# A change to a kernel

A Trainium2 kernel in Tile. Each change is traced through the code before it is run; then its result is given, and at the end why.

## The inputs

From the reference program:

~~~python
D_MODEL = 2048
BATCH = 1
SEQ = 256
DEPTH = 1
HEAD_DIM = 128
A_HEADS = 4
MOBA_BLOCK = 256
MOBA_TOPK = 3
MOBA_Q_CHUNK = 64
B_HEADS = 4
FOX_Q_BLOCK = 128
CONV_CH = 512
CONV_WIDTH = 31
D_Q_HEADS = 8
D_KV_HEADS = 2
D_HEAD_DIM = 64
WINDOW = 128
N_BUCKETS = 32
MAX_DISTANCE = 1024
N_BIAS_HEADS = A_HEADS + D_Q_HEADS
N_BRANCHES = 4
D_FF = -(-8 * D_MODEL // (3 * 256)) * 256
RMS_EPS = 1e-6
LN_EPS = 1e-5
A_W = A_HEADS * HEAD_DIM
B_W = B_HEADS * HEAD_DIM
D_QW = D_Q_HEADS * D_HEAD_DIM
D_KVW = D_KV_HEADS * D_HEAD_DIM
IN_SPLITS = (A_W, A_W, A_W, B_W, B_W, B_W, B_HEADS, 2 * CONV_CH, D_QW, D_KVW, D_KVW, N_BRANCHES * D_MODEL)
IN_OFFSETS = tuple(int(v) for v in np.cumsum(IN_SPLITS)[:-1])
IN_W = int(sum(IN_SPLITS))
kernel_name = 'hybrid_gated_moba_fox_conformer_swa'
_drawn_inputs = setup_inputs
def setup_inputs(seed: int = 0) -> dict:
    key = jax.random.key(seed)
    ks = jax.random.split(key, 24)
    d = D_MODEL
    return {
        'x': _normal(ks[0], (BATCH, SEQ, d), 1.0),
        'c': _normal(ks[1], (BATCH, d), 1.0),
        'rel_bias': _normal(ks[2], (N_BUCKETS, N_BIAS_HEADS), 0.5),
        'w_mod': _normal(ks[3], (DEPTH, d, 6 * d), 0.5 * d ** -0.5),
        'b_mod': _normal(ks[4], (DEPTH, 6 * d), 0.02),
        'mix_norm_pre': 1.0 + _normal(ks[5], (DEPTH, d), 0.05),
        'mix_norm_post': 1.0 + _normal(ks[6], (DEPTH, d), 0.05),
        'w_in': _normal(ks[7], (DEPTH, d, IN_W), d ** -0.5),
        'fox_bias': jax.random.uniform(ks[8], (DEPTH, B_HEADS), jnp.float32, minval=1.0, maxval=4.0),
        'conv_w': _normal(ks[9], (DEPTH, CONV_WIDTH, CONV_CH), CONV_WIDTH ** -0.5),
        'conv_b': _normal(ks[10], (DEPTH, CONV_CH), 0.02),
        'conv_ln_g': 1.0 + _normal(ks[11], (DEPTH, CONV_CH), 0.05),
        'conv_ln_b': _normal(ks[12], (DEPTH, CONV_CH), 0.02),
        'sinks': _normal(ks[13], (DEPTH, D_Q_HEADS), 1.0),
        'w_branch_a': _normal(ks[14], (DEPTH, A_W, d), A_W ** -0.5),
        'w_branch_b': _normal(ks[15], (DEPTH, B_W, d), B_W ** -0.5),
        'w_branch_c': _normal(ks[16], (DEPTH, CONV_CH, d), CONV_CH ** -0.5),
        'w_branch_d': _normal(ks[17], (DEPTH, D_QW, d), D_QW ** -0.5),
        'w_out': _normal(ks[18], (DEPTH, d, d), d ** -0.5),
        'ffn_norm_pre': 1.0 + _normal(ks[19], (DEPTH, d), 0.05),
        'ffn_norm_post': 1.0 + _normal(ks[20], (DEPTH, d), 0.05),
        'w_ffn_gate': _normal(ks[21], (DEPTH, d, D_FF), d ** -0.5),
        'w_ffn_up': _normal(ks[22], (DEPTH, d, D_FF), d ** -0.5),
        'w_ffn_down': _normal(ks[23], (DEPTH, D_FF, d), D_FF ** -0.5),
    }
def setup_inputs(seed=0):
    import zlib
    import numpy as np
    out = dict(_drawn_inputs(seed))
    spreads = {}
    factors = {'mix_norm_pre': 3.018,
     'mix_norm_post': 3.629,
     'conv_b': 7.81,
     'conv_ln_g': 5.115,
     'conv_ln_b': 27.658,
     'sinks': 22.089,
     'ffn_norm_pre': 2.962,
     'ffn_norm_post': 4.12}
    for name, (base, spread) in spreads.items():
        noise = np.random.default_rng([zlib.crc32(name.encode()), seed]).standard_normal(out[name].shape)
        drawn = base * np.exp(spread * noise) if base else spread * noise
        out[name] = __import__('jax').numpy.asarray(drawn.astype(out[name].dtype))
    for name, factor in factors.items():
        out[name] = (out[name] * factor).astype(out[name].dtype)
    return out
~~~

## The kernel

This version passes the check below. Parts that the changes do not touch are left out, as marked.

~~~python
from contextlib import ExitStack
import numpy as np
import concourse.bass as bass
import concourse.bacc as bacc
import concourse.tile as tile
from concourse import mybir
from concourse.bass_utils import run_bass_kernel_spmd
F32 = mybir.dt.float32
F32R = mybir.dt.float32r
AF = mybir.ActivationFunctionType
ALU = mybir.AluOpType
PSUM = bass.MemoryType.PSUM
DRAM = bass.MemoryType.DRAM
P = 128
T = 256
D = 2048
KD = D // P
FF = 5632
KF = FF // P
NF = FF // 512
RMS_EPS = 1e-6
LN_EPS = 1e-5
TAPS = 31
NEG = -3.0e38
NRAW = 4
NSPLIT = 5
NSLOT = 30
STAGES = ((0, 1), (1, 3), (3, 6), (6, 10), (10, 16))
EARLY_GATES = 5
LAG = 2
LEAD = 2
HOP = 3
POOLS = (2,3,0,0,0)
LEADS = (0, 0, 0, 0, 0)
HEADS = (1, 1, 1, 1, 1)
MAXBG = 2
BUDGET = 1.0
CUT = 0
F_FIRST = 4
F_EARLY = 14
POOL_BACK = 28
POOL_EVERY = 2
ORDER = (2, 0, 1, 3)
PROJ = ("cg", "ca", "dkv", "aq", "ak", "av", "bq", "bk", "bv", "dq")
def _tiles(w):
    k, n = w.shape
    return np.ascontiguousarray(w.reshape(k // P, P, n // 512, 512).transpose(2, 1, 0, 3))
def _cols(v):
    return np.ascontiguousarray(v.reshape(-1, P).T)
def layout(i):
    w_in = np.asarray(i["w_in"])[0]
    off = np.cumsum([0, 512, 512, 512, 512, 512, 512, 4, 1024, 512, 128, 128])
    aq, ak, av, bq, bk, bv, bf, cu, dq, dk, dv, gl = off.tolist()
    hp = np.concatenate([np.concatenate([np.arange(64) + 64 * c, np.arange(64) + 64 * (c + 4)]) for c in range(4)])
    a = {}
    starts = {"cg": cu + 512, "ca": cu, "aq": aq, "ak": ak, "av": av, "bq": bq, "bk": bk, "bv": bv}
    mats = []
    for n in PROJ:
        if n == "dkv":
            continue
        cols = dq + hp if n == "dq" else np.arange(starts[n], starts[n] + 512)
        mats.append(w_in[:, cols])
    for b in ORDER:
        for j in range(4):
            s = gl + 2048 * b + 512 * j
            mats.append(w_in[:, s:s + 512])
    a["w_in"] = np.ascontiguousarray(np.stack(mats).reshape(25, KD, P, 512).transpose(0, 2, 1, 3))
    kv = np.concatenate([np.arange(dk, dk + 128), np.arange(dv, dv + 128), np.arange(bf, bf + 4)])
    a["w_kv"] = np.ascontiguousarray(w_in[:, kv].reshape(KD, P, 260).transpose(1, 0, 2))
    br = [np.asarray(i["w_branch_" + n])[0] for n in "abc"] + [np.asarray(i["w_branch_d"])[0][hp]]
    a["w_br"] = np.stack([_tiles(w) for w in br])
    a["w_out"] = _tiles(np.asarray(i["w_out"])[0])
    a["w_gate"] = _tiles(np.asarray(i["w_ffn_gate"])[0])
    a["w_up"] = _tiles(np.asarray(i["w_ffn_up"])[0])
# ... lines 75 to 87 left out
    a["k_tri"] = np.triu(np.ones((P, P), f))
    a["k_sel"] = np.repeat(np.eye(4, dtype=f)[:, :, None], T, axis=2).reshape(4, 1024)
    dist = 255 - np.arange(384)
    limits = np.array([16, 21, 27, 35, 46, 59, 77, 99, 128, 166, 216])
    dd = np.maximum(dist, 0)
    bucket = np.where(dd < 16, dd, 15 + (dd[:, None] >= limits).sum(1))
    hot = np.zeros((32, 384), f)
    hot[bucket, np.arange(384)] = 1.0
# ... lines 96 to 101 left out
class Kernel:
    def __init__(self, ctx, tc, a, out):
        self.tc, self.nc, self.a, self.out = tc, tc.nc, a, out
        pool = lambda name, bufs, **k: ctx.enter_context(tc.tile_pool(name=name, bufs=bufs, **k))
# ... lines 106 to 114 left out
        self.units, self.subs = [], []
# ... lines 116 to 118 left out
    def name(self, s):
        self.count += 1
        return f"{s}_{self.count}"
    def slot(self, dt=F32):
        return self.slotp.tile([P, 1024], dt, name=self.name("slot"), tag="slot")
    def small(self):
        return self.smallp.tile([P, 512], F32, name=self.name("ps"), tag="ps")
    def stat(self, n):
        return self.statp.tile([P, n], F32, name=self.name("st"), tag="st")
    def fixed(self, n, dt=F32):
        return self.const.tile([P, n], dt, name=self.name("cst"))
    def const_in(self, key, eng=None):
        src = self.a[key]
        t = self.const.tile(list(src.shape), F32, name="in_" + key)
        (eng or self.nc.gpsimd).dma_start(t, src)
        return t
    def row_in(self, dst, src, n):
        self.nc.gpsimd.dma_start(dst, bass.AP(tensor=src.tensor, offset=src.offset, ap=[[0, P], [1, n]]))
    def unit(self, ap, nk, n):
        self.units.append({"ap": ap, "n": nk * n, "subs": 0})
        return len(self.units) - 1
    def gemm(self, w, k0, k1, n, lhs, post, tail=0, head=0, spare=0):
        state = {}
        subs = []
        for ka in range(k0, k1, 4):
            kb = min(ka + 4, k1)
            u = self.unit(w[:, ka:kb], kb - ka, n)
            for k in range(ka, kb, 2):
                subs.append(self.sub(u, k, (k - ka) * n, n, min(2, kb - k)))
        self.subs += subs
        last = len(subs) - 1
        groups = [subs[:head]] if head else []
        groups += [[x] for x in subs[head:len(subs) - tail]]
        groups += [subs[-tail:]] if tail else []
        for x in subs[:spare]:
            x["spare"] = True
        for g in groups:
            g[0]["events"] = ev = []
            order = [(0, 1)] if len(g) == 1 else [(0,), (1,)]
            for ts in order:
                for x in g:
                    ev.append(self.event(x, ts, state, k0, k1, n, lhs, post, x is subs[-1]))
    def sub(self, u, k, off, n, nk):
        self.units[u]["subs"] += 1
        return {"kind": "w", "u": u, "off": off, "n": n, "k": k, "nk": nk, "spare": False}
    def event(self, s, ts, state, k0, k1, n, lhs, post, last):
        def run():
            self.gemm_pe(s, ts, state, k0, k1, n, lhs)
            if last:
                post(state["acc"], ts)
            if 1 in ts:
                s["wh"] = s["wl"] = None
                self.ahead -= not s["spare"]
        return run
    def first_event(self, s, i, post):
        def run():
            acc = [self.small(), self.small()]
            wh, wl = (s[n].rearrange("p (k n) -> p k n", k=2)[:, i] for n in ("wh", "wl"))
            xh, xl = self.lhs_h(0)
            for t in range(2):
                for m, (x, w) in enumerate(((xh, wh), (xh, wl), (xl, wh))):
                    self.nc.tensor.matmul(acc[t], lhsT=x[:, t * P:(t + 1) * P], rhs=w, start=m == 0, stop=m == 2)
            post(acc, (0, 1))
            if i == 1:
                s["wh"] = s["wl"] = None
                self.ahead -= 1
        return run
    def gemm_pe(self, s, ts, state, k0, k1, n, lhs):
        nc = self.nc
        k = s["k"]
        if k == k0 and 0 in ts:
            state["acc"] = [self.small(), self.small()]
        acc = state["acc"]
        wh = s["wh"].rearrange("p (k n) -> p k n", k=s["nk"])
        wl = s["wl"].rearrange("p (k n) -> p k n", k=s["nk"])
        for i in range(s["nk"]):
            xh, xl = lhs(k + i)
            for t in ts:
                for m, (x, w) in enumerate(((xh, wh), (xh, wl), (xl, wh))):
                    nc.tensor.matmul(acc[t][:, :n], lhsT=x[:, t * P:(t + 1) * P], rhs=w[:, i, :],
                                     start=(k + i == k0 and m == 0), stop=(k + i == k1 - 1 and m == 2))
    def mod(self, idx, tail):
        u = self.unit(self.a["w_mod"][idx], 1, D)
        self.units[u]["subs"] = 1
        self.subs.append({"kind": "m", "u": u, "idx": idx, "tail": tail})
    def load(self, u):
        if u < len(self.units):
            d = self.units[u]
            raw = self.rawp.tile([P, 2048], F32, name=self.name("raw"), tag="raw")
            dst = raw[:, :d["n"]].rearrange("p (k n) -> p k n", k=d["ap"].shape[1])
            self.nc.sync.dma_start(dst, d["ap"])
            d["raw"], d["left"] = raw, d["subs"]
    def split(self, q):
        if q >= len(self.subs):
            return
        nc, s = self.nc, self.subs[q]
        d = self.units[s["u"]]
        raw = d["raw"]
        if s["kind"] == "m":
            nc.vector.tensor_tensor_reduce(raw, raw, self.c_act, scale=1.0, scalar=0.0, op0=ALU.mult, op1=ALU.add,
                                           accum_out=self.mcol[:, s["idx"]:s["idx"] + 1])
            if s["tail"]:
                s["tail"]()
        else:
            n = s["nk"] * s["n"]
            if s["spare"]:
                wh, wl = self.slot(F32R), self.slot(F32R)
            else:
                wh = self.splitp.tile([P, 1024], F32R, name=self.name("wh"), tag="wh")
                wl = self.splitp.tile([P, 1024], F32R, name=self.name("wl"), tag="wl")
                self.ahead += 1
            r = raw[:, s["off"]:s["off"] + n]
            nc.scalar.activation(wh[:, :n], r, AF.Copy)
            eng = nc.gpsimd if s.get("pool") else nc.vector
            eng.tensor_tensor(wl[:, :n], r, wh[:, :n].bitcast(F32), op=ALU.subtract)
            s["wh"], s["wl"] = wh[:, :n], wl[:, :n]
        d["left"] -= 1
        if d["left"] == 0:
            self.load(s["u"] + NRAW)
    def drive(self):
        for q, s in enumerate(self.subs):
            if s["kind"] == "m":
                self.fill()
                continue
            for ev in s.get("events", ()):
                self.fill()
                self.step()
                ev()
            if "post" in s:
                s["post"]()
        while self.bg or self.queue:
            self.step()
    def fill(self):
        while self.nxt < len(self.subs):
            s = self.subs[self.nxt]
            if s["kind"] == "w" and not s["spare"] and self.ahead >= NSPLIT:
                return
            self.split(self.nxt)
            self.nxt += 1
    def spawn(self, g, wait=0):
        self.bg.append([g, wait])
    def step(self):
        spent = 0.0
        while self.queue and sum(len(i) > 2 for i in self.bg) < MAXBG:
            self.bg.append([self.queue.pop(0), 0, True])
        for item in list(self.bg):
            if item[1] > 0:
                item[1] -= 1
                continue
            if spent >= BUDGET:
                continue
            try:
                item[1], cost = next(item[0])
                item[1] -= 1
                spent += cost
            except StopIteration:
                self.bg.remove(item)
    def hilo(self, hi, lo, src, scale=None):
        nc = self.nc
        if scale is None:
            nc.scalar.activation(hi, src, AF.Copy)
            nc.vector.tensor_tensor(lo, src, hi.bitcast(F32), op=ALU.subtract)
        else:
            nc.scalar.activation(hi, src, AF.Copy, scale=scale)
            nc.vector.scalar_tensor_tensor(lo, src, scale, hi.bitcast(F32), op0=ALU.mult, op1=ALU.subtract)
    def rstd(self, sums, width, eps):
        nc = self.nc
        n = sums.shape[-1]
        r = self.stat(1)
        if n > 1:
            nc.vector.reduce_sum(r, sums, axis=mybir.AxisListType.X)
        else:
            nc.vector.tensor_copy(r, sums)
        nc.vector.tensor_scalar(r, r, 1.0 / width, eps, op0=ALU.mult, op1=ALU.add)
        nc.scalar.activation(r, r, AF.Sqrt)
        o = self.stat(1)
        nc.vector.reciprocal(o, r)
        return o
    def setup(self):
        nc = self.nc
        self.c_col = self.fixed(KD)
        nc.sync.dma_start(self.c_col, self.a["c"])
        self.ident = self.const_in("k_ident", nc.sync)
        self.x = {}
        self.load_x(0)
# ... lines 304 to 308 left out
        at = 0
# ... lines 310 to 320 left out
        nc.scalar.activation(self.c_col, self.c_col, AF.Silu)
        nc.scalar.activation(self.stat(1), self.ones[:, 0:1], AF.Sqrt)
    def load_x(self, t):
        for h in range(2):
            self.x[t, h] = s = self.slot()
            self.nc.sync.dma_start(s, self.a["x"][t * P:(t + 1) * P, h * 1024:(h + 1) * 1024])
    def c_rows(self, h):
        nc = self.nc
        diag = self.hrp.tile([P, 4, P], F32, name=self.name("hr"), tag="hr")
        ps = self.small()
        for k in range(4):
            nc.vector.tensor_scalar(diag[:, k], self.ident, self.c_col[:, 4 * h + k:4 * h + k + 1], None, op0=ALU.mult)
            nc.tensor.matmul(ps[:, k * P:(k + 1) * P], lhsT=self.ones, rhs=diag[:, k], start=True, stop=True)
        return lambda: nc.vector.tensor_copy(self.c_act[:, h * 512:(h + 1) * 512], ps)
    def setup_late(self):
        nc = self.nc
# ... lines 337 to 343 left out
        nc.vector.memset(tab[:32, :13], 0.0)
        nc.gpsimd.dma_start(tab[:32, :12], self.a["rel_bias"])
        nc.gpsimd.dma_start(tab[:32, 512:896], self.a["k_hot"])
        mask = self.slot()
        nc.gpsimd.dma_start(mask[:13, :384], self.a["k_mask"])
        yield 8, 0.0
        ps = self.small()
        nc.tensor.matmul(ps[:13, :384], lhsT=tab[:32, :13], rhs=tab[:32, 512:896], start=True, stop=True)
        yield 1, 0.0
        nc.vector.tensor_tensor(mask[:13, 512:896], ps[:13, :384], mask[:13, :384], op=ALU.add)
        self.rvec = self.dramp.tile([13, 384], F32, name="rvec")
        nc.gpsimd.dma_start(self.rvec, mask[:13, 512:896])
    def bias_tile(self, h0, n):
        s = self.slot()
        v = s[:, :n * 256].rearrange("p (h k) -> p h k", h=n)
        r = self.rvec[:, :]
        self.nc.gpsimd.dma_start(v, bass.AP(tensor=r.tensor, offset=r.offset + h0 * 384, ap=[[1, P], [384, n], [1, 256]]))
        return v
    def sumsq(self, srcs):
        n = len(srcs)
        st = self.stat(n)
        for i, s in enumerate(srcs):
            junk = self.small()
            w = s.shape[-1]
            self.nc.scalar.activation(junk[:, :w], s, AF.Square, accum_out=st[:, i:i + 1])
        return st
    def x_start(self):
        nc = self.nc
        self.xnT = [None] * 4
        self.xpair = 0
        chunks = lambda t: [self.x[t, h][:, s * 512:(s + 1) * 512] for h in range(2) for s in range(2)]
        self.dr = self.slot()[:, :2 * P].rearrange("p (t q) -> p t q", t=2)
        def diag(t, st):
            nc.vector.tensor_scalar(self.dr[:, t], self.ident, self.rstd(st, D, RMS_EPS), None, op0=ALU.mult)
        copies = [self.c_rows(h) for h in range(2)]
        st = self.sumsq(chunks(0))
        copies[0]()
        copies.append(self.c_rows(2))
        copies[1]()
        copies.append(self.c_rows(3))
        copies[2]()
        copies[3]()
        diag(0, st)
        self.split(self.nxt)
        self.nxt += 1
        diag(1, self.sumsq(chunks(1)))
        self.x_pair()
        self.x_pair()
    def x_pair(self):
        nc = self.nc
        p = self.xpair
        if p == 8:
            return
        self.xpair += 1
        ps = self.small().rearrange("p (c t) -> p c t", c=2)
        for c in range(2):
            k = 2 * p + c
            for t in range(2):
                nc.tensor.matmul(ps[:, c, t * P:(t + 1) * P], lhsT=self.x[t, k // 8][:, (k % 8) * P:(k % 8 + 1) * P],
                                 rhs=self.dr[:, t], start=True, stop=True)
        if p % 2 == 0:
            self.xnT[p // 2] = self.slot().rearrange("p (c t) -> p c t", c=4)
        nc.scalar.activation(self.xnT[p // 2][:, (p % 2) * 2:(p % 2) * 2 + 2], ps, AF.Copy)
        if p % 4 == 3:
            self.x.pop((0, p // 4))
            self.x.pop((1, p // 4))
        if p == 7:
            self.dr = None
    def mod_chunk(self, n, k):
        nc = self.nc
        sh, sc = (k, KD + k) if n == "m" else (3 * KD + k, 4 * KD + k)
        A, B = getattr(self, "A_" + n)[:, k:k + 1], getattr(self, "B_" + n)[:, k:k + 1]
        v = self.stat(1)
        nc.vector.tensor_scalar(v, self.mcol[:, sc:sc + 1], self.b_mod[:, sc:sc + 1], 1.0, op0=ALU.add, op1=ALU.add)
        nc.vector.tensor_tensor(A, v, getattr(self, "norm_" + n)[:, k:k + 1], op=ALU.mult)
        nc.vector.tensor_tensor(B, self.mcol[:, sh:sh + 1], self.b_mod[:, sh:sh + 1], op=ALU.add)
        if n == "f":
            return
        if k % 4 == 0:
            self.hT.append(tuple(self.slot(F32R).rearrange("p (c t) -> p c t", c=4) for _ in range(2)))
        if k % 2:
            self.x_pair()
        hraw = self.hrp.tile([P, T], F32, name=self.name("hr"), tag="hr")
        nc.vector.tensor_scalar(hraw, self.xnT[k // 4][:, k % 4], A, B, op0=ALU.mult, op1=ALU.add)
        hi, lo = self.hT[k // 4]
        self.hilo(hi[:, k % 4], lo[:, k % 4], hraw)
        if k % 4 == 3:
            self.xnT[k // 4] = None
    def lhs_h(self, k):
        hi, lo = self.hT[k // 4]
        return hi[:, k % 4], lo[:, k % 4]
    def proj_post(self, name, n, first, last):
        def post(acc, ts):
            nc = self.nc
            gate = last and name[0] == "g"
            if first:
                self.part[name] = self.slot()[:, :2 * n].rearrange("p (t n) -> p t n", t=2)
                for t in ts:
                    nc.scalar.activation(self.part[name][:, t], acc[t][:, :n], AF.Tanh if gate else AF.Copy,
                                         scale=0.5 if gate else 1.0)
            else:
                tmp = self.slot()[:, :2 * n].rearrange("p (t n) -> p t n", t=2)
                for t in ts:
                    nc.scalar.activation(tmp[:, t], acc[t][:, :n], AF.Copy)
                nc.gpsimd.tensor_tensor(self.part[name], self.part[name], tmp, op=ALU.add)
                if gate:
                    self.spawn(self.late_tanh(self.part[name]), HOP)
            if last:
                self.done_proj(name)
        return post
    def late_tanh(self, v):
        self.nc.scalar.activation(v, v, AF.Tanh, scale=0.5)
        yield 1, 0.0
    def done_proj(self, name):
        self.ready.add(name)
        for key, need, fn in self.waiting[:]:
            if need <= self.ready:
                self.waiting.remove((key, need, fn))
                self.queue.append(fn())
    def conv(self):
        nc = self.nc
        g, a = self.part.pop("cg"), self.part.pop("ca")
        nc.scalar.activation(g, g, AF.Tanh, scale=0.5)
        yield 1, 0.0
# ... lines 468 to 499 left out
        ps = self.small()
# ... lines 501 to 510 left out
        ps = self.small()
# ... lines 512 to 524 left out
        hi, lo = (self.slot(F32R).rearrange("p (c t) -> p c t", c=4) for _ in range(2))
# ... lines 526 to 529 left out
    def flip(self, v):
        step, size = v.ap[-1]
        return bass.AP(tensor=v.tensor, offset=v.offset + (size - 1) * step, ap=list(v.ap)[:-1] + [[-step, size]])
    def feature_major(self, src, n, scale, flip=False):
        nc = self.nc
        dst = self.slot()[:, :n * T].rearrange("p (c t) -> p c t", c=n)
# ... lines 536 to 549 left out
    def softmax_probs(self, heads, logits, bias, sink):
        nc = self.nc
        res = {}
        for t in (1, 0):
            L = 256 if t else 128
# ... lines 555 to 598 left out
        ps = self.small().rearrange("p (h q) -> p h q", h=4)
# ... lines 600 to 605 left out
    def values(self, ps, h, vsrc, c0, n, pt, b):
        nc = self.nc
        pt0, pt1 = pt
        v = lambda s: vsrc[:, s, c0:c0 + n]
        nc.tensor.matmul(ps[b:b + n, :P], lhsT=v(0), rhs=pt0[:, h, :P], start=True, stop=True)
        nc.tensor.matmul(ps[b:b + n, P:], lhsT=v(0), rhs=pt0[:, h, P:], start=True, stop=False)
        nc.tensor.matmul(ps[b:b + n, P:], lhsT=v(1), rhs=pt1[:, h], start=False, stop=True)
    def branch_out(self, i, emit):
        hi, lo = (self.slot(F32R).rearrange("p (c t) -> p c t", c=4) for _ in range(2))
        for c0 in (0, 2):
            ps = self.small().rearrange("p (c t) -> p c t", c=2)
            for c in range(2):
                emit(ps[:, c], c0 + c)
            yield 1, 0.0
            self.hilo(hi[:, c0:c0 + 2], lo[:, c0:c0 + 2], ps)
            yield 1, 0.6
        yield HOP, 0.0
        self.branch[i] = (hi, lo)
    def attn_a(self):
        nc = self.nc
        bias = self.bias_tile(0, 4)
        qT = yield from self.feature_major(self.part.pop("aq"), 4, P ** -0.5, True)
        kT = yield from self.feature_major(self.part.pop("ak"), 4, 1.0)
        def logits(ps, h, t, L):
            nc.tensor.matmul(ps, lhsT=qT[:, h, t * P:(t + 1) * P], rhs=kT[:, h, :L], start=True, stop=True)
        pt = yield from self.softmax_probs(4, logits, lambda h: bias[:, h], None)
        v = self.part.pop("av")
        yield from self.branch_out(0, lambda ps, h: self.values(ps, h, v, h * P, P, pt, 0))
# ... lines 634 to 643 left out
        nc.scalar.activation(u, u, AF.Exp, scale=-1.0)
        nc.scalar.activation(w, u, AF.Ln, bias=1.0)
# ... lines 646 to 653 left out
        bias = self.bias_tile(12, 1)
        yield HOP, 0.8
        ps = self.small()
# ... lines 657 to 666 left out
        def logits(ps, h, t, L):
            nc.tensor.matmul(ps, lhsT=qT[:, h, t * P:(t + 1) * P], rhs=kT[:, h, :L], start=True, stop=False)
            nc.tensor.matmul(ps, lhsT=sel[:, h, :P], rhs=neg[:, :L], start=False, stop=False)
            nc.tensor.matmul(ps, lhsT=cum[:, t * P:(t + 1) * P], rhs=sel[:, h, :L], start=False, stop=True)
# ... lines 671 to 682 left out
            def logits(ps, h, t, L):
                nc.tensor.matmul(ps, lhsT=qT[64 * g:64 * g + 64, h, t * P:(t + 1) * P],
                                 rhs=kT[64 * g:64 * g + 64, 0, :L], start=True, stop=True)
            pt = yield from self.softmax_probs(4, logits, lambda h: bias[:, h], self.sinks[:, 4 * g:4 * g + 4])
            pts.append(pt)
        def emit(ps, c):
            for g in range(2):
                self.values(ps, c, kv, P + 64 * g, 64, pts[g], 64 * g)
        yield from self.branch_out(3, emit)
    def y_post(self, j, n, i):
        def post(acc, ts):
            nc = self.nc
            g = self.part.pop(f"g{j}{i}")
            if n == 0:
                self.y[j] = self.slot().rearrange("p (t n) -> p t n", t=2)
                for t in range(2):
                    nc.vector.scalar_tensor_tensor(self.y[j][:, t], g[:, t], 1.0, acc[t], op0=ALU.add, op1=ALU.mult)
                return
            for t in range(2):
                nc.vector.scalar_tensor_tensor(g[:, t], g[:, t], 1.0, acc[t], op0=ALU.add, op1=ALU.mult)
            for t in range(2):
                nc.vector.tensor_tensor(self.y[j][:, t], self.y[j][:, t], g[:, t], op=ALU.add)
            if n == 3:
                self.spawn(self.to_lhs(self.y.pop(j), self.yT, 0.5), LEAD)
        return post
    def to_lhs(self, src, dst, scale):
        nc = self.nc
        hi, lo = (self.slot(F32R).rearrange("p (c t) -> p c t", c=4) for _ in range(2))
        dst.append((hi, lo))
        for c0 in (0, 2):
            ps = self.small().rearrange("p (c t) -> p c t", c=2)
            for c in range(2):
                for t in range(2):
                    nc.tensor.transpose(ps[:, c, t * P:(t + 1) * P], src[:, t, (c0 + c) * P:(c0 + c + 1) * P], self.ident)
            yield 1, 0.0
            self.hilo(hi[:, c0:c0 + 2], lo[:, c0:c0 + 2], ps, scale)
            yield 1, 0.6
    def gt_tail(self, n, k):
# ... lines 721 to 725 left out
        if k % 4 == 0:
            self.diag = self.hrp.tile([P, 4, P], F32, name=self.name("hr"), tag="hr")
        nc.vector.tensor_scalar(self.diag[:, k % 4], self.ident, v, None, op0=ALU.mult)
        if k % 8 == 0:
            self.gg[n].append(self.slot())
        if k % 4 == 3:
            self.spawn(self.gt_rows(self.gg[n][k // 8][:, (k % 8 - 3) * P:(k % 8 + 1) * P], self.diag), 5)
    def gt_rows(self, dst, diag):
        nc = self.nc
        ps = self.small()
        for i in range(4):
            nc.tensor.matmul(ps[:, i * P:(i + 1) * P], lhsT=self.ones, rhs=diag[:, i], start=True, stop=True)
        yield 1, 0.0
        nc.scalar.activation(dst, ps, AF.Copy)
    def norm_post(self, n, j):
        def post(acc, ts):
            nc = self.nc
            if j == 0:
                self.zs = [self.statp.tile([P, 4], F32, name=self.name("zs"), tag="zs") for _ in range(2)]
                self.zg = {}
                self.dummy = self.stat(1)
                nc.scalar.activation(self.dummy, self.ones[:, 0:1], AF.Sqrt)
            for t in ts:
                if j % 2 == 0:
                    self.zg[t, j // 2] = self.slot()
                junk = self.small()
                nc.scalar.activation(junk, acc[t], AF.Square, accum_out=self.zs[t][:, j:j + 1])
                nc.vector.tensor_tensor(self.zg[t, j // 2][:, (j % 2) * 512:(j % 2) * 512 + 512], acc[t],
                                        self.gg[n][j // 2][:, (j % 2) * 512:(j % 2) * 512 + 512], op=ALU.mult)
            if j == 3:
                if 1 in ts:
                    self.gg[n] = []
                for t in ts:
                    if n == "m":
                        self.residual_m(t)
                    else:
                        self.residual_f(t)
        return post
    def prefetch_x(self):
        self.xr = {}
        for t in range(2):
            for h in range(2):
                s = self.slot()
                self.nc.gpsimd.dma_start(s, self.a["x"][t * P:(t + 1) * P, h * 1024:(h + 1) * 1024])
                self.xr[t, h] = s
    def residual_m(self, t):
        nc = self.nc
        if t == 0:
            self.x2 = self.dramp.tile([T, D], F32, name="x2")
            self.xn = {}
        else:
            self.yT = []
            self.hT = [tuple(self.slot(F32R).rearrange("p (c t) -> p c t", c=4) for _ in range(2)) for _ in range(4)]
            self.hT_half(0, 0)
            self.hT_half(0, 1)
        r = self.rstd(self.zs[t], D, RMS_EPS)
        st = self.stat(2)
        for h in range(2):
            z, x = self.zg.pop((t, h)), self.xr[t, h]
            nc.vector.scalar_tensor_tensor(x, z, r, x, op0=ALU.mult, op1=ALU.add)
            nc.scalar.activation(z, x, AF.Square, accum_out=st[:, h:h + 1])
            self.xn[t, h] = z
        r2 = self.rstd(st, D, RMS_EPS)
        for h in range(2):
            nc.vector.tensor_scalar(self.xn[t, h], self.xr[t, h], r2, None, op0=ALU.mult)
            nc.gpsimd.dma_start(self.x2[t * P:(t + 1) * P, h * 1024:(h + 1) * 1024], self.xr.pop((t, h)))
    def hT_half(self, t, h):
        nc = self.nc
        for c in (2 * h, 2 * h + 1):
            ps = self.small().rearrange("p (c t) -> p c t", c=4)
            raw = self.hrp.tile([P, 4, P], F32, name=self.name("hr"), tag="hr")
            for i in range(4):
                k = 4 * c + i
                nc.tensor.transpose(ps[:, i], self.xn[t, h][:, (k % 8) * P:(k % 8 + 1) * P], self.ident)
            for i in range(4):
                k = 4 * c + i
                nc.vector.tensor_scalar(raw[:, i], ps[:, i], self.A_f[:, k:k + 1], self.B_f[:, k:k + 1],
                                        op0=ALU.mult, op1=ALU.add)
            hi, lo = self.hT[c]
            self.hilo(hi[:, :, t * P:(t + 1) * P], lo[:, :, t * P:(t + 1) * P], raw)
        self.xn.pop((t, h))
    def residual_f(self, t):
        nc = self.nc
        if t:
            self.uT = []
        r = self.rstd(self.zs[t], D, RMS_EPS)
        for h in range(2):
            z, x = self.zg.pop((t, h)), self.xr.pop((t, h))
            for q in range(2):
                v = slice(q * 512, q * 512 + 512)
                nc.vector.scalar_tensor_tensor(x[:, v], z[:, v], r, x[:, v], op0=ALU.mult, op1=ALU.add)
                nc.sync.dma_start(self.out[t * P:(t + 1) * P, h * 1024 + q * 512:h * 1024 + q * 512 + 512], x[:, v])
    def prefetch_x2(self):
        self.xr = {}
        for t in range(2):
            for h in range(2):
                s = self.slot()
                self.nc.gpsimd.dma_start(s, self.x2[t * P:(t + 1) * P, h * 1024:(h + 1) * 1024])
                self.xr[t, h] = s
    def ffn_gate_post(self, f):
        def post(acc, ts):
            self.silu = self.slot().rearrange("p (t n) -> p t n", t=2)
            for t in ts:
                self.nc.scalar.activation(self.silu[:, t], acc[t], AF.Silu)
        return post
    def ffn_up_post(self, f):
        def post(acc, ts):
            u, self.silu = self.silu, None
            for t in range(2):
                self.nc.vector.tensor_tensor(u[:, t], u[:, t], acc[t], op=ALU.mult)
            if f == NF - 1:
                self.hT = []
            self.spawn(self.to_lhs(u, self.uT, None), LEAD)
        return post
    def lhs_f(self, k):
        if k == 0:
            self.first_k += 1
            if self.first_k == 2:
                self.hT_half(1, 0)
                self.hT_half(1, 1)
        return self.lhs_h(k)
    def lhs_of(self, attr):
        def lhs(k):
            hi, lo = getattr(self, attr)[k // 4]
            return hi[:, k % 4], lo[:, k % 4]
        return lhs
    def plan(self):
        a = self.a
        self.hT, self.part, self.ready = [], {}, set()
        self.first_k = 0
        self.branch, self.y, self.yT, self.uT = {}, {}, [], []
        self.gg = {"m": [], "f": []}
        self.waiting = [("c", {"cg", "ca"}, self.conv), ("a", {"aq", "ak", "av"}, self.attn_a),
                        ("b", {"bq", "bk", "bv", "dkv"}, self.attn_b),
                        ("d", {"dq", "dkv", "bv"}, self.attn_d)]
        widx = {}
        for n in PROJ:
            if n != "dkv":
                widx[n] = len(widx)
        names = list(PROJ)
        gates = [f"g{j}{b}" for b in ORDER for j in range(4)]
        for n in gates:
            widx[n] = len(widx)
        def w_tile(n, k0, k1, first, last):
            width = 260 if n == "dkv" else 512
            w = a["w_kv"] if n == "dkv" else a["w_in"][widx[n]]
            self.gemm(w, k0, k1, width, self.lhs_h, self.proj_post(n, width, first, last))
        def m_chunk(n, k):
            sh, sc = (k, KD + k) if n == "m" else (3 * KD + k, 4 * KD + k)
            self.mod(sc, None)
            self.mod(sh, lambda: self.mod_chunk(n, k))
        def gt(n, k):
            self.mod((2 if n == "m" else 5) * KD + k, lambda: self.gt_tail(n, k))
        def mix(ws, ms, lead=0, head=0):
            groups_w, groups_m = [], []
            for lst, fns in ((groups_w, ws), (groups_m, ms)):
                for fn in fns:
                    n0, u0 = len(self.subs), len(self.units)
                    fn()
                    by = {}
                    for s in self.subs[n0:]:
                        by.setdefault(s["u"], []).append(s)
                    lst += [(self.units[u], by[u]) for u in sorted(by)]
                    del self.subs[n0:]
                    del self.units[u0:]
            W, M = max(len(groups_w) - lead, 1), len(groups_m)
            mi = 0
            for wi in range(len(groups_w)):
                self.place(groups_w[wi])
                if wi + 1 < head:
                    continue
                while mi < M and mi * W < (wi + 1) * M:
                    self.place(groups_m[mi])
                    mi += 1
            while mi < M:
                self.place(groups_m[mi])
                mi += 1
        group = names + gates[:EARLY_GATES]
        def first_chunk(ns):
            u = self.unit(a["w_in"][widx[ns[0]]:widx[ns[0]] + len(ns), :, 0].rearrange("w p n -> p w n"), len(ns), 512)
            for i in range(0, len(ns), 2):
                s = self.sub(u, 0, i * 512, 512, 2)
                s["events"] = [self.first_event(s, j, self.proj_post(ns[i + j], 512, True, False)) for j in range(2)]
                self.subs.append(s)
        def two_chunks(ns, k0, last):
            src = a["w_in"][widx[ns[0]]:widx[ns[0]] + len(ns), :, k0:k0 + 2]
            u = self.unit(src.rearrange("w p k n -> p w (k n)"), len(ns), 1024)
            for i, n in enumerate(ns):
                s = self.sub(u, k0, i * 1024, 512, 2)
                post = self.proj_post(n, 512, False, last)
                s["events"] = [self.event(s, (0, 1), {}, k0, k0 + 2, 512, self.lhs_h, post, True)]
                self.subs.append(s)
        m_chunk("m", 0)
        wide = [n for n in group if n != "dkv"]
        for si, (k0, k1) in enumerate(STAGES):
            nxt = STAGES[si + 1] if si + 1 < len(STAGES) else (0, 0)
            ws = [lambda n=n: w_tile(n, k0, k1, k0 == 0, k1 == KD) for n in group]
            if si == 0:
                ws = [lambda i=i: first_chunk(wide[i:i + 4]) for i in range(0, len(wide), 4)]
                ws.append(lambda: w_tile("dkv", 0, 1, True, False))
            elif k1 - k0 == 2:
                ws = [lambda i=i: two_chunks(wide[i:i + 2], k0, k1 == KD) for i in range(0, len(wide), 2)]
                ws.insert(1, lambda: w_tile("dkv", k0, k1, False, k1 == KD))
            ms = [lambda k=k: m_chunk("m", k) for k in range(*nxt)]
            if not ms:
                ms = [lambda k=k: m_chunk("f", k) for k in range(F_FIRST)]
            at = len(self.subs)
            mix(ws, ms, LEADS[si], HEADS[si])
            if POOLS[si]:
                self.pool_range(at, len(self.subs), POOLS[si])
        pool0 = len(self.subs) - POOL_BACK
        def full(n):
            return lambda: w_tile(n, 0, KD, True, True)
        def y_tile(n, j):
            def lhs(k):
                i = ORDER[n]
                while i not in self.branch:
                    self.step()
                hi, lo = self.branch[i]
                return hi[:, k], lo[:, k]
            return lambda: self.gemm(a["w_br"][ORDER[n], j], 0, 4, 512, lhs, self.y_post(j, n, ORDER[n]))
        seq = [full(n) for n in gates[EARLY_GATES:]]
        for n in range(3):
            for j in range(4):
                seq.insert(min(LAG + 8 * n + 2 * j, len(seq)), y_tile(n, j))
        mix(seq[:CUT], [])
        mix(seq[CUT:], [lambda k=k: m_chunk("f", k) for k in range(F_FIRST, F_EARLY)] + [lambda k=k: gt("m", k) for k in range(KD)])
        mix([y_tile(3, j) for j in range(4)], [])
        lhs_y = self.lhs_of("yT")
        def out_tile(n):
            self.gemm(a["w_out"][n], 0, KD, 512, lhs_y, self.norm_post("m", n), tail=4 * (n == 3))
            if n == 1:
                self.subs[-1]["post"] = self.prefetch_x
        mix([lambda n=n: out_tile(n) for n in range(4)], [lambda k=k: m_chunk("f", k) for k in range(F_EARLY, KD)], 5)
        self.pool_range(pool0, len(self.subs), POOL_EVERY)
        def ffn(f):
            self.gemm(a["w_gate"][f], 0, KD, 512, self.lhs_f if f == 0 else self.lhs_h, self.ffn_gate_post(f),
                      head=4 * (f == 0), spare=4 * (f == 0))
            self.gemm(a["w_up"][f], 0, KD, 512, self.lhs_h, self.ffn_up_post(f))
        ffn(0)
        mix([lambda f=f: ffn(f) for f in range(1, 8)], [lambda k=k: gt("f", k) for k in range(KD)])
        for f in range(8, NF):
            ffn(f)
        lhs_u = self.lhs_of("uT")
        def down(n):
            self.gemm(a["w_down"][n], 0, KF, 512, lhs_u, self.norm_post("f", n), tail=4 * (n == 3))
        for n in range(4):
            down(n)
        self.subs[-12]["post"] = self.prefetch_x2
    def pool_range(self, a, b, every):
        w = [s for s in self.subs[a:b] if s["kind"] == "w"]
        for s in w[::every]:
            s["pool"] = True
    def place(self, g):
        u, subs = g
        self.units.append(u)
        for s in subs:
            s["u"] = len(self.units) - 1
            self.subs.append(s)
def build(tc, a, out):
    with ExitStack() as ctx:
        k = Kernel(ctx, tc, a, out)
        k.plan()
        k.setup()
        k.x_start()
        k.spawn(k.setup_late(), 4)
        k.drive()
def kernel(**inputs):
    arrays = layout(inputs)
    nc = bacc.Bacc("TRN2", target_bir_lowering=False, num_devices=1)
    feeds, a = {}, {}
    for n, v in arrays.items():
        feeds[f"in_{n}_dram"] = v
        a[n] = nc.dram_tensor(f"in_{n}_dram", v.shape, mybir.dt.from_np(v.dtype), kind="ExternalInput").ap()
    out = nc.dram_tensor("out_0_dram", (T, D), F32, kind="ExternalOutput").ap()
    with tile.TileContext(nc) as tc:
        build(tc, a, out)
    r = run_bass_kernel_spmd(nc, [feeds], core_ids=[0])
    return r.results[0]["out_0_dram"].reshape(1, T, D)
~~~

## The check

Each version is built for the chip and then run in the instruction-level simulator with its race detector on. The run must end, and the outputs must be finite and agree with the reference within bounds. A version can fail by a data race, a semaphore race, a deadlock, NaN or inf, wrong values, a read of memory that it has not written, or a refusal by the build. The simulator fills memory that was never written with NaN and refuses most reads of bytes that still belong to an earlier tile. Tile gives a tile its slot at its first write; tiles of one tag take their slots in the order in which the code first writes them, while other ready work may be reordered; a deadlock over slots is found when the kernel is built.

## Change 1, to the kernel above

~~~diff
--- before.py
+++ after.py
@@ -30,12 +30,17 @@
 LAG = 2
 LEAD = 2
 HOP = 3
-POOLS = (2,3,0,0,0)
+POOLS = (2, 4, 0, 0, 0)
 LEADS = (0, 0, 0, 0, 0)
 HEADS = (1, 1, 1, 1, 1)
 MAXBG = 2
 BUDGET = 1.0
 CUT = 0
+TAIL_M = 7
+HEAD_F = 8
+GATES_F = ((5, 2), (6, 2), (7, 2))
+POOL_F = 2
+LATE_K = 4
 F_FIRST = 4
 F_EARLY = 14
 POOL_BACK = 28
@@ -150,7 +155,7 @@
         groups = [subs[:head]] if head else []
         groups += [[x] for x in subs[head:len(subs) - tail]]
         groups += [subs[-tail:]] if tail else []
-        for x in subs[:spare]:
+        for x in subs[:spare] if spare > 0 else subs[len(subs) + spare:]:
             x["spare"] = True
         for g in groups:
             g[0]["events"] = ev = []
@@ -251,6 +256,8 @@
     def fill(self):
         while self.nxt < len(self.subs):
             s = self.subs[self.nxt]
+            if s.get("gate") and not s["gate"]():
+                return
             if s["kind"] == "w" and not s["spare"] and self.ahead >= NSPLIT:
                 return
             self.split(self.nxt)
@@ -372,9 +379,9 @@
         self.xnT = [None] * 4
         self.xpair = 0
         chunks = lambda t: [self.x[t, h][:, s * 512:(s + 1) * 512] for h in range(2) for s in range(2)]
-        self.dr = self.slot()[:, :2 * P].rearrange("p (t q) -> p t q", t=2)
         def diag(t, st):
-            nc.vector.tensor_scalar(self.dr[:, t], self.ident, self.rstd(st, D, RMS_EPS), None, op0=ALU.mult)
+            nc.vector.tensor_scalar(self.diags[:, t], self.ident, self.rstd(st, D, RMS_EPS), None, op0=ALU.mult)
+        self.diags = self.slot()[:, :2 * P].rearrange("p (t q) -> p t q", t=2)
         copies = [self.c_rows(h) for h in range(2)]
         st = self.sumsq(chunks(0))
         copies[0]()
@@ -400,7 +407,7 @@
             k = 2 * p + c
             for t in range(2):
                 nc.tensor.matmul(ps[:, c, t * P:(t + 1) * P], lhsT=self.x[t, k // 8][:, (k % 8) * P:(k % 8 + 1) * P],
-                                 rhs=self.dr[:, t], start=True, stop=True)
+                                 rhs=self.diags[:, t], start=True, stop=True)
         if p % 2 == 0:
             self.xnT[p // 2] = self.slot().rearrange("p (c t) -> p c t", c=4)
         nc.scalar.activation(self.xnT[p // 2][:, (p % 2) * 2:(p % 2) * 2 + 2], ps, AF.Copy)
@@ -408,7 +415,7 @@
             self.x.pop((0, p // 4))
             self.x.pop((1, p // 4))
         if p == 7:
-            self.dr = None
+            self.diags = None
     def mod_chunk(self, n, k):
         nc = self.nc
         sh, sc = (k, KD + k) if n == "m" else (3 * KD + k, 4 * KD + k)
@@ -779,16 +786,20 @@
             self.hT_half(0, 0)
             self.hT_half(0, 1)
         r = self.rstd(self.zs[t], D, RMS_EPS)
-        st = self.stat(2)
+        st = self.stat(4)
         for h in range(2):
             z, x = self.zg.pop((t, h)), self.xr[t, h]
             nc.vector.scalar_tensor_tensor(x, z, r, x, op0=ALU.mult, op1=ALU.add)
-            nc.scalar.activation(z, x, AF.Square, accum_out=st[:, h:h + 1])
-            self.xn[t, h] = z
-        r2 = self.rstd(st, D, RMS_EPS)
+            for q in range(2):
+                junk = self.small()
+                nc.scalar.activation(junk, x[:, q * 512:q * 512 + 512], AF.Square,
+                                     accum_out=st[:, 2 * h + q:2 * h + q + 1])
+            nc.gpsimd.dma_start(self.x2[t * P:(t + 1) * P, h * 1024:(h + 1) * 1024], x)
+        self.xd[t] = z[:, :P]
+        nc.vector.tensor_scalar(self.xd[t], self.ident, self.rstd(st, D, RMS_EPS), None, op0=ALU.mult)
         for h in range(2):
-            nc.vector.tensor_scalar(self.xn[t, h], self.xr[t, h], r2, None, op0=ALU.mult)
-            nc.gpsimd.dma_start(self.x2[t * P:(t + 1) * P, h * 1024:(h + 1) * 1024], self.xr.pop((t, h)))
+            self.xn[t, h] = self.xr.pop((t, h))
+        self.x2_done += 1
     def hT_half(self, t, h):
         nc = self.nc
         for c in (2 * h, 2 * h + 1):
@@ -796,14 +807,22 @@
             raw = self.hrp.tile([P, 4, P], F32, name=self.name("hr"), tag="hr")
             for i in range(4):
                 k = 4 * c + i
-                nc.tensor.transpose(ps[:, i], self.xn[t, h][:, (k % 8) * P:(k % 8 + 1) * P], self.ident)
+                nc.tensor.matmul(ps[:, i], lhsT=self.xn[t, h][:, (k % 8) * P:(k % 8 + 1) * P], rhs=self.xd[t],
+                                 start=True, stop=True)
             for i in range(4):
                 k = 4 * c + i
-                nc.vector.tensor_scalar(raw[:, i], ps[:, i], self.A_f[:, k:k + 1], self.B_f[:, k:k + 1],
-                                        op0=ALU.mult, op1=ALU.add)
-            hi, lo = self.hT[c]
-            self.hilo(hi[:, :, t * P:(t + 1) * P], lo[:, :, t * P:(t + 1) * P], raw)
+                if c % 2:
+                    nc.scalar.activation(raw[:, i], ps[:, i], AF.Identity, scale=self.A_f[:, k:k + 1],
+                                         bias=self.B_f[:, k:k + 1])
+                else:
+                    nc.vector.tensor_scalar(raw[:, i], ps[:, i], self.A_f[:, k:k + 1], self.B_f[:, k:k + 1],
+                                            op0=ALU.mult, op1=ALU.add)
+            hi, lo = (v[:, :, t * P:(t + 1) * P] for v in self.hT[c])
+            nc.scalar.activation(hi, raw, AF.Copy)
+            (nc.gpsimd if c % 2 else nc.vector).tensor_tensor(lo, raw, hi.bitcast(F32), op=ALU.subtract)
         self.xn.pop((t, h))
+        if h:
+            self.xd[t] = None
     def residual_f(self, t):
         nc = self.nc
         if t:
@@ -838,11 +857,10 @@
             self.spawn(self.to_lhs(u, self.uT, None), LEAD)
         return post
     def lhs_f(self, k):
-        if k == 0:
-            self.first_k += 1
-            if self.first_k == 2:
-                self.hT_half(1, 0)
-                self.hT_half(1, 1)
+        if k == LATE_K and self.first_k == 0:
+            self.first_k = 1
+            self.hT_half(1, 0)
+            self.hT_half(1, 1)
         return self.lhs_h(k)
     def lhs_of(self, attr):
         def lhs(k):
@@ -852,7 +870,7 @@
     def plan(self):
         a = self.a
         self.hT, self.part, self.ready = [], {}, set()
-        self.first_k = 0
+        self.first_k, self.x2_done, self.xd = 0, 0, {}
         self.branch, self.y, self.yT, self.uT = {}, {}, [], []
         self.gg = {"m": [], "f": []}
         self.waiting = [("c", {"cg", "ca"}, self.conv), ("a", {"aq", "ak", "av"}, self.attn_a),
@@ -953,16 +971,22 @@
         mix([y_tile(3, j) for j in range(4)], [])
         lhs_y = self.lhs_of("yT")
         def out_tile(n):
-            self.gemm(a["w_out"][n], 0, KD, 512, lhs_y, self.norm_post("m", n), tail=4 * (n == 3))
+            self.gemm(a["w_out"][n], 0, KD, 512, lhs_y, self.norm_post("m", n), tail=TAIL_M * (n == 3),
+                      spare=(5 - TAIL_M) * (n == 3))
             if n == 1:
                 self.subs[-1]["post"] = self.prefetch_x
         mix([lambda n=n: out_tile(n) for n in range(4)], [lambda k=k: m_chunk("f", k) for k in range(F_EARLY, KD)], 5)
         self.pool_range(pool0, len(self.subs), POOL_EVERY)
         def ffn(f):
             self.gemm(a["w_gate"][f], 0, KD, 512, self.lhs_f if f == 0 else self.lhs_h, self.ffn_gate_post(f),
-                      head=4 * (f == 0), spare=4 * (f == 0))
+                      head=HEAD_F * (f == 0))
             self.gemm(a["w_up"][f], 0, KD, 512, self.lhs_h, self.ffn_up_post(f))
+        at = len(self.subs)
         ffn(0)
+        for i, need in GATES_F:
+            self.subs[at + i]["gate"] = lambda need=need: self.x2_done >= need
+            self.subs[at + i]["spare"] = True
+        self.pool_range(at, at + 8, POOL_F)
         mix([lambda f=f: ffn(f) for f in range(1, 8)], [lambda k=k: gt("f", k) for k in range(KD)])
         for f in range(8, NF):
             ffn(f)
~~~

### Trace

1. The diff, in order.
- Constants: `POOLS` stage 1 goes from 3 to 4. New are TAIL_M=7, HEAD_F=8, GATES_F, POOL_F=2 and LATE_K=4.
- `gemm`: a negative `spare` marks the last subs (tag "slot" instead of "wh"/"wl").
- `fill`: an optional gate stops splitting.
- `x_start`/`x_pair`: `self.dr` becomes `self.diags`, one slot.
- `residual_m`: `st` is 4 wide, junk goes to tag "ps", the x2 stores move earlier, the diagonal goes in `z[:, :P]`, and xn is the unscaled x.
- `hT_half`: a matmul with `self.xd[t]` replaces the transpose. Odd c uses ScalarE Identity and a GpSimd subtract.
- `lhs_f`: the t=1 half is built at k=4.
- `plan`: new counters. `out_tile(3)` has tail 7, spare -2. `ffn(0)` has head 8, gates on subs 5, 6, 7, and a pool range over 8 subs.

2. `diags` rename. `gt_tail` uses `self.diag`, another name. `x_pair` reads `self.diags`, which is assigned before `x_pair` is first called. The slot is still first written by `diag(0, st)`. In `x_start` the local `diag` is a function and does not collide. Closed.

3. Spare arithmetic. For n=0..2, `spare=(5 - TAIL_M) * False` is 0, so `subs[len(subs) + 0:]` is empty; every default call gives the same. For n=3, 16 k-chunks in twos give 8 subs and spare=-2 marks subs 6 and 7. Groups are [0], then [1..7]. After sub 0's event `ahead` drops to 4; `fill` splits sub 5, making 5, then the two spares, then stops at ffn sub 0 with `ahead >= NSPLIT`. All seven tail subs are therefore split before the first tail event.

4. Slots there. Could 30 run out? Live by last access: yT 8, gg 2, zg 4, xr 4, spares 4, giving 22. The old hT and branch tiles have no later access. At the next stage: hT 8, x 4, diagonals 2, ffn spares 6, giving 20. Slots do not run out.

5. Gates. The (1,) tail events of subs 1..5 release five splits, so ffn subs 0..4 are split. Sub 5 waits for `x2_done >= 2`. `residual_m(0)` makes it 1 and `residual_m(1)`, in the last tail event, makes it 2. The next event's `fill` then splits 5, 6 and 7 as spares, and stops at w_up's first sub. `s["wh"]` exists for all eight before `ffn(0)`'s first event runs. No Python failure and no wait cycle.

6. `residual_m` data. `x` is written by the scalar_tensor_tensor, then only read: by the two Square calls (512 columns into a 512-column bank), the x2 store and later matmuls. `st` has columns 0..3, all written: 2h+q = 0,1,2,3. After the loop `z` is zg[t,1], whose last read is the multiply-add. Writing 128 columns over it is a tracked write after read. `xd` starts as {} in `plan`, and is set at t=0 before `hT_half(0, 0)`.

7. `hT_half` arithmetic. The Trainium skill's TensorE page gives `lhsT.T @ rhs`. lhsT is [token, feature] and rhs is diag(rstd) over tokens, so the result is x[token,feature]·rstd[token] at [feature, token]. That equals the old transpose of the scaled row. Four start/stop matmuls use disjoint columns of a bank and none accumulates later, so a cleared bit costs nothing. Identity with [P,1] scale and bias gives A·ps+B. The GpSimd subtract touches raw, hi and lo, all in SBUF; no PSUM operand. All A_f chunks were placed before the last five out units. Closed.

8. `lhs_f`. Group order in `ffn(0)`: are the t=1 columns of hT written before they are read? With head 8 the events are (0,) for subs k=0,2,...,14, then (1,) for the same. At sub k=4 in pass (0,), `first_k` is 0, so both `hT_half(1, ...)` calls are emitted. Pass (0,) reads only columns 0:P, and pass (1,) comes later. Closed.

9. What does head=8 do to the post? `groups = [subs[:head]]` is now all 8 subs, and `subs[head:len(subs) - tail]` is subs[8:8], empty. The length is not 1, so `order = [(0,), (1,)]`. The last sub (k=14) is in this group, and `last` is `x is subs[-1]`, so `post(state["acc"], ts)` runs twice: with ts=(0,), then with ts=(1,). Before, head was 4, the last sub stood alone, and its post ran once with (0, 1).

10. That post is `ffn_gate_post(0)`: `self.silu = self.slot().rearrange(...)` sits outside the loop over ts. By hand:
- ts=(0,): slot S1 is made; `activation(self.silu[:, 0], acc[0], AF.Silu)` writes its columns 0..511.
- ts=(1,): `self.silu` is rebound to a new slot S2; only `[:, 1]`, columns 512..1023, is written.
S1 has no further name and no reader.

11. Who reads S2? The w_up gemm has head 0 and tail 0, so its post runs once. `ffn_up_post`: `u, self.silu = self.silu, None`, then `for t in range(2)`: `tensor_tensor(u[:, t], u[:, t], acc[t], op=ALU.mult)`. At t=0 it reads S2's columns 0..511. Does any line write them under S2? Only the activation in `ffn_gate_post` writes silu tiles, and its ts=(0,) call wrote S1. No line does. By then the ring of 30 slots has been used many times, so the bytes belong to an earlier tile, and the check refuses such a read. Were they never written, they would be NaN.

12. Does the out tile with tail 7 have the same fault? `norm_post("m", 3)` at j=3 does not create zg (3 % 2 is 1), loops over ts, and handles each t separately. It was already called in halves with tail 4. Closed.

13. Remaining places. `pool_range(at, at+8, 2)` marks subs 0, 2, 4, 6; their subtract operands are in SBUF. Stage 1's pool spacing of 4 only moves subtracts between GpSimd and VectorE. The omitted `__init__` sets the pool sizes for "ps", "st" and "hr"; the printed lines do not show those sizes, and nothing here is rested on them.

14. Weighing. The slot count, gates, diagonal matmul and t=1 timing close. The rebinding of `self.silu` is certain on every schedule: the first `ffn_up_post` reads half a tile that nothing wrote. It comes ahead of any wrong output value. The forecast is a failure by a read of memory that was not written or still holds another tile's data.

Verdict before the run: it reads memory that it has not written, or goes out of bounds (chance of passing: 3 in 100).

### Result

The version read memory that it had not written, or went out of bounds.

~~~text
RuntimeError: Attempt to read data for sbuf tensor slot_1469_7141 (id: 1159) accessed memory that's potentially conflicting with
  - slot_1285_6202 (line 128, 
~~~

## Trying a fix

Steps 10 and 11 found it: the read tile `slot_1469_7141` fits S2, and `slot_1285_6202`, on whose entry line 128 stands before the cut, an earlier holder of those bytes. A repair can give both halves one tile, made only when `ts` contains 0.

~~~diff
--- before.py
+++ after.py
@@ -844,5 +844,6 @@
     def ffn_gate_post(self, f):
         def post(acc, ts):
-            self.silu = self.slot().rearrange("p (t n) -> p t n", t=2)
+            if 0 in ts:
+                self.silu = self.slot().rearrange("p (t n) -> p t n", t=2)
             for t in ts:
                 self.nc.scalar.activation(self.silu[:, t], acc[t], AF.Silu)
~~~

With `ts` (0,) the tile is made and its first half written; with (1,) the same tile gets the second half, so `ffn_up_post` reads only written columns. A call with (0, 1) is unchanged. One slot fewer is taken, and it stays held through the second pass, beside about 20 live tiles of 30. The remaining risk is a fault in the new gates, spares or `hT_half` that the refused read hid; the trace closed those, so passing is likely. Chance of passing: 90 in 100.

The patched version passed the check.

The run confirms that, with one tile kept across both calls, the check passes; that says nothing of a chip, on which the patched version was not run. The patch cures the fault: both halves now land in the tile that `ffn_up_post` reads. It gives up no part of the change. The other posts called in halves show no such slip. The forecast's 30 slots rest on `NSLOT`; the pool's creation is left out. Its "about 20 live tiles" is too high for the second pass: by last use 14 others are live then, 8 of hT and 6 ffn spares, since the four x tiles and two diagonals have their last use before it.

## Why change 1 failed

The rule is the check's own: it refuses most reads of bytes that were not written under the same tile, this one among them.

A chip would be harmed: the product for tokens 0 to 127 of the first 512 FFN columns would use stale bytes. Not run.

The trace in hindsight. Steps 9 to 11 decided it, and their conclusion holds. One sentence of step 11 is too wide: the multiply in `ffn_up_post` also writes the silu tile, in place, but only over columns that it reads in the same instruction, so it cannot supply them. Recounted: 8 subs per tile of 16 chunks; 8+2+4+4+4 = 22 slots, then 8+4+2+6 = 20; gates open at `x2_done` 2; 16 out units less 5 leave 11 for the last two A_f chunks. Steps 4 and 11 take 30 slots from `NSLOT`, while the pool's creation is in the left-out part of `__init__`; step 13 admits unseen pool sizes. The patched version's pass settles, for the simulator, the doubts on slots, gates, spare subs, the diagonal matmul and the later t=1 half. The trace named no second fault, and the run showed none.

To carry over. When a change moves a gemm's last sub into a head or tail group that runs once per token half, check that the second call of its post callback does not drop what the first call wrote: each half that a later reader takes must have been written in the tile from which it is read. One tile for both calls does this, and so does a tile kept for each half if the reader takes each half from its own tile.
